# Earlier start of the second group's query projection: filler work moved ahead of and between the first attention score steps

A Trainium2 kernel in Tile, reviewed for correctness before it was run.

## The reference

~~~python
import jax
import jax.numpy as jnp
from jax import lax
import numpy as np
D_MODEL = 1024
BATCH = 1
SEQ = 512
DEPTH = 1
GRID_W = 64
CTX_LEN = 256
EPS = 1e-6
N_MOD = 6
HG_HEADS = 8
HG_DK = 128
HG_DV = 128
HG_WIDTH = HG_HEADS * HG_DK
HG_CHUNK = 32
CONV_WIDTH = D_MODEL
CONV_K = 3
N_HEADS = 16
N_KV_HEADS = 4
HEAD_DIM = 64
GQA_GROUP = N_HEADS // N_KV_HEADS
ATTN_WIDTH = N_HEADS * HEAD_DIM
KV_WIDTH = N_KV_HEADS * HEAD_DIM
Q_BLOCK = 128
ROPE_THETA = 10000.0
ATTN_SCALE = HEAD_DIM ** -0.5
N_BRANCHES = 3
IN_SPLITS = (HG_WIDTH,) * 5 + (CONV_WIDTH,) * 3 + (ATTN_WIDTH, KV_WIDTH, KV_WIDTH) + (D_MODEL,) * N_BRANCHES
IN_WIDTH = 5 * HG_WIDTH + 3 * CONV_WIDTH + ATTN_WIDTH + 2 * KV_WIDTH + N_BRANCHES * D_MODEL
N_EXPERTS = 16
EXPERT_FF = 1024
CAPACITY_FACTOR = 2
kernel_name = 'hybrid_diffusion_hgrn2_conv_gqa_ecmoe'
def rmsnorm(x, g):
    xf = x.astype(jnp.float32)
    y = xf * lax.rsqrt(jnp.mean(xf * xf, axis=-1, keepdims=True) + EPS)
    return (y * g).astype(x.dtype)
def modulation(cvec, w, b):
    mod = jax.nn.silu(cvec) @ w + b
    return jnp.split(mod[:, None, :], N_MOD, axis=-1)
def modulate(h, g, shift, scale):
    return rmsnorm(h, g) * (1 + scale) + shift
def project(h, w_in):
    p = h @ w_in
    return jnp.split(p, np.cumsum(IN_SPLITS)[:-1].tolist(), axis=-1)
def to_heads(t, d):
    return t.reshape(t.shape[0], t.shape[1], -1, d)
def axial_rope_tables(n):
    rows = n // GRID_W
    row = jnp.repeat(jnp.arange(rows), GRID_W).astype(jnp.float32)
    col = jnp.tile(jnp.arange(GRID_W), rows).astype(jnp.float32)
    inv = ROPE_THETA ** (-jnp.arange(0, HEAD_DIM // 2, 2, dtype=jnp.float32) / (HEAD_DIM // 2))
    ang = jnp.concatenate([row[:, None] * inv, col[:, None] * inv], axis=-1)
    return jnp.cos(ang), jnp.sin(ang)
def apply_rope(x, cos, sin):
    x1, x2 = x[..., 0::2], x[..., 1::2]
    c, s = cos[None, :, None, :], sin[None, :, None, :]
    return jnp.stack([x1 * c - x2 * s, x1 * s + x2 * c], axis=-1).reshape(x.shape).astype(x.dtype)
def hgrn_chunk_scan(q, log_f, k, v, s0):
    bsz, n, h, _ = q.shape
    dv = v.shape[-1]
    nc = n // HG_CHUNK
    def chunks(t):
        return t.astype(jnp.float32).reshape(bsz, nc, HG_CHUNK, h, t.shape[-1]).transpose(1, 0, 3, 2, 4)
    lower = jnp.tril(jnp.ones((HG_CHUNK, HG_CHUNK), dtype=bool))[:, :, None]
    def step(s, blk):
        qc, lfc, kc, vc = blk
        b = jnp.cumsum(lfc, axis=2)
        decay = jnp.exp(jnp.where(lower, b[:, :, :, None, :] - b[:, :, None, :, :], -jnp.inf))
        a = jnp.einsum('bhtd,bhsd,bhtsd->bhts', qc, kc, decay)
        o = jnp.einsum('bhts,bhse->bhte', a, vc) + jnp.einsum('bhtd,bhde->bhte', qc * jnp.exp(b), s)
        b_last = b[:, :, -1:, :]
        s_new = jnp.exp(b_last)[:, :, 0, :, None] * s + jnp.einsum('bhsd,bhse->bhde', kc * jnp.exp(b_last - b), vc)
        return s_new, o
    s_fin, o = lax.scan(step, s0, (chunks(q), chunks(log_f), chunks(k), chunks(v)))
    return o.transpose(1, 0, 3, 2, 4).reshape(bsz, n, h, dv), s_fin
def hgrn_direction(q, z, v, lb, s0, reverse):
    z = z.astype(jnp.float32)
    lb = lb.reshape(HG_HEADS, HG_DK)
    log_f = jnp.logaddexp(jnp.log(lb), jnp.log1p(-lb) + jax.nn.log_sigmoid(z))
    k = (1.0 - lb) * jax.nn.sigmoid(-z)
    if reverse:
        q, log_f, k, v = (jnp.flip(t, axis=1) for t in (q, log_f, k, v))
    o, s = hgrn_chunk_scan(q, log_f, k, v, s0)
    if reverse:
        o = jnp.flip(o, axis=1)
    return o, s
def hgrn_readout(o, g, norm_g):
    o = rmsnorm(o, norm_g.reshape(HG_HEADS, HG_DV))
    return o.reshape(o.shape[0], o.shape[1], HG_WIDTH).astype(g.dtype) * jax.nn.silu(g)
def depthwise_conv3(u, w):
    return lax.conv_general_dilated(u, w[:, None, :].astype(u.dtype), window_strides=(1,), padding='SAME',
                                    dimension_numbers=('NWC', 'WIO', 'NWC'), feature_group_count=CONV_WIDTH)
def gqa_softmax(qg, k, v):
    s = jnp.einsum('bqkgd,bskd->bkgqs', qg, k).astype(jnp.float32) * ATTN_SCALE
    p = jax.nn.softmax(s, axis=-1)
    return jnp.einsum('bkgqs,bskd->bqkgd', p.astype(v.dtype), v)
def attend_latent(q, k_lat, v_lat, k_ctx, v_ctx):
    bsz, n = q.shape[:2]
    k_all = jnp.concatenate([k_ctx, k_lat], axis=1)
    v_all = jnp.concatenate([v_ctx, v_lat], axis=1)
    qb = q.reshape(bsz, n // Q_BLOCK, Q_BLOCK, N_KV_HEADS, GQA_GROUP, HEAD_DIM).transpose(1, 0, 2, 3, 4, 5)
    o = lax.map(lambda qi: gqa_softmax(qi, k_all, v_all), qb)
    return o.transpose(1, 0, 2, 3, 4, 5).reshape(bsz, n, ATTN_WIDTH)
def attend_ctx(q, k, v):
    bsz, n = q.shape[:2]
    o = gqa_softmax(q.reshape(bsz, n, N_KV_HEADS, GQA_GROUP, HEAD_DIM), k, v)
    return o.reshape(bsz, n, ATTN_WIDTH)
def merge(pr, o_a, o_b, o_c, w_proj_a, w_proj_b, w_proj_c, w_out):
    ga, gb, gc = (jax.nn.sigmoid(t) for t in pr[11:14])
    y = ga * (o_a @ w_proj_a) + gb * (o_b @ w_proj_b) + gc * (o_c @ w_proj_c)
    return y @ w_out
def token_mixer(h_lat, h_ctx, w_in, lb_fwd, lb_bwd, hg_norm_g, conv_w, q_norm_g, k_norm_g,
                w_proj_a, w_proj_b, w_proj_c, w_out, cos, sin, ctx_out):
    pl = project(h_lat, w_in)
    pc = project(h_ctx, w_in)
    bsz = h_lat.shape[0]
    zero_state = jnp.zeros((bsz, HG_HEADS, HG_DK, HG_DV), jnp.float32)
    qc_h, ic_h = to_heads(pc[0], HG_DK), to_heads(pc[3], HG_DV)
    ql_h, il_h = to_heads(pl[0], HG_DK), to_heads(pl[3], HG_DV)
    oc_f, sc_f = hgrn_direction(qc_h, to_heads(pc[1], HG_DK), ic_h, lb_fwd, zero_state, False)
    oc_b, sc_b = hgrn_direction(qc_h, to_heads(pc[2], HG_DK), ic_h, lb_bwd, zero_state, True)
    ol_f, _ = hgrn_direction(ql_h, to_heads(pl[1], HG_DK), il_h, lb_fwd, sc_f, False)
    ol_b, _ = hgrn_direction(ql_h, to_heads(pl[2], HG_DK), il_h, lb_bwd, sc_b, True)
    a_lat = hgrn_readout(ol_f + ol_b, pl[4], hg_norm_g)
    b_lat = pl[5] * depthwise_conv3(pl[6] * pl[7], conv_w)
    q_l = apply_rope(rmsnorm(to_heads(pl[8], HEAD_DIM), q_norm_g), cos, sin)
    k_l = apply_rope(rmsnorm(to_heads(pl[9], HEAD_DIM), k_norm_g), cos, sin)
    v_l = to_heads(pl[10], HEAD_DIM)
    k_c = rmsnorm(to_heads(pc[9], HEAD_DIM), k_norm_g)
    v_c = to_heads(pc[10], HEAD_DIM)
    c_lat = attend_latent(q_l, k_l, v_l, k_c, v_c)
    y_lat = merge(pl, a_lat, b_lat, c_lat, w_proj_a, w_proj_b, w_proj_c, w_out)
    if not ctx_out:
        return y_lat, None
    a_ctx = hgrn_readout(oc_f + oc_b, pc[4], hg_norm_g)
    b_ctx = pc[5] * depthwise_conv3(pc[6] * pc[7], conv_w)
    q_c = rmsnorm(to_heads(pc[8], HEAD_DIM), q_norm_g)
    att_c = attend_ctx(q_c, k_c, v_c)
    y_ctx = merge(pc, a_ctx, b_ctx, att_c, w_proj_a, w_proj_b, w_proj_c, w_out)
    return y_lat, y_ctx
def expert_choice_ffn(h, router_w, w_gate, w_up, w_down):
    bsz, n, d = h.shape
    cap = CAPACITY_FACTOR * n // N_EXPERTS
    aff = jax.nn.softmax((h @ router_w).astype(jnp.float32), axis=-1)
    w_sel, idx = lax.top_k(aff.transpose(0, 2, 1), cap)
    xs = jax.vmap(lambda hb, ib: hb[ib])(h, idx)
    hid = jax.nn.silu(jnp.einsum('becd,edf->becf', xs, w_gate)) * jnp.einsum('becd,edf->becf', xs, w_up)
    ys = jnp.einsum('becf,efd->becd', hid, w_down) * w_sel[..., None].astype(h.dtype)
    return jax.vmap(lambda yb, ib: jnp.zeros((n, d), h.dtype).at[ib.reshape(-1)].add(yb.reshape(-1, d)))(ys, idx)
def setup_inputs(seed: int = 0) -> dict:
    key = jax.random.key(seed)
    ks = jax.random.split(key, 23)
    def nrm(k, shape, scale):
        return jax.random.normal(k, shape, jnp.float32) * scale
    return {
        'x': nrm(ks[0], (BATCH, SEQ, D_MODEL), 1.0),
        'c': nrm(ks[1], (BATCH, D_MODEL), 1.0),
        'ctx': nrm(ks[2], (BATCH, CTX_LEN, D_MODEL), 1.0),
        'c_ctx': nrm(ks[3], (D_MODEL,), 1.0),
        'ada_w': nrm(ks[4], (DEPTH, D_MODEL, N_MOD * D_MODEL), 0.5 * D_MODEL ** -0.5),
        'ada_b': nrm(ks[5], (DEPTH, N_MOD * D_MODEL), 0.02),
        'norm1_g': 1.0 + nrm(ks[6], (DEPTH, D_MODEL), 0.1),
        'norm2_g': 1.0 + nrm(ks[7], (DEPTH, D_MODEL), 0.1),
        'w_in': nrm(ks[8], (DEPTH, D_MODEL, IN_WIDTH), D_MODEL ** -0.5),
        'hg_lb_logits': nrm(ks[9], (DEPTH, 2, HG_WIDTH), 1.0),
        'hg_norm_g': 1.0 + nrm(ks[10], (DEPTH, HG_WIDTH), 0.1),
        'conv_w': nrm(ks[11], (DEPTH, CONV_K, CONV_WIDTH), CONV_K ** -0.5),
        'q_norm_g': 1.0 + nrm(ks[12], (DEPTH, HEAD_DIM), 0.1),
        'k_norm_g': 1.0 + nrm(ks[13], (DEPTH, HEAD_DIM), 0.1),
        'w_proj_a': nrm(ks[14], (DEPTH, HG_WIDTH, D_MODEL), HG_WIDTH ** -0.5),
        'w_proj_b': nrm(ks[15], (DEPTH, CONV_WIDTH, D_MODEL), CONV_WIDTH ** -0.5),
        'w_proj_c': nrm(ks[16], (DEPTH, ATTN_WIDTH, D_MODEL), ATTN_WIDTH ** -0.5),
        'w_out': nrm(ks[17], (DEPTH, D_MODEL, D_MODEL), D_MODEL ** -0.5),
        'router_w': nrm(ks[18], (DEPTH, D_MODEL, N_EXPERTS), D_MODEL ** -0.5),
        'w_gate': nrm(ks[19], (DEPTH, N_EXPERTS, D_MODEL, EXPERT_FF), D_MODEL ** -0.5),
        'w_up': nrm(ks[20], (DEPTH, N_EXPERTS, D_MODEL, EXPERT_FF), D_MODEL ** -0.5),
        'w_down': nrm(ks[21], (DEPTH, N_EXPERTS, EXPERT_FF, D_MODEL), EXPERT_FF ** -0.5),
        'final_norm_g': 1.0 + nrm(ks[22], (D_MODEL,), 0.1),
    }
def reference(x, c, ctx, c_ctx, ada_w, ada_b, norm1_g, norm2_g, w_in, hg_lb_logits, hg_norm_g, conv_w,
              q_norm_g, k_norm_g, w_proj_a, w_proj_b, w_proj_c, w_out, router_w, w_gate, w_up, w_down,
              final_norm_g):
    cos, sin = axial_rope_tables(x.shape[1])
    lb = jnp.cumsum(jax.nn.softmax(hg_lb_logits.astype(jnp.float32), axis=0), axis=0)
    lb = lb - lb[:1]
    h_ctx = ctx
    for l in range(DEPTH):
        ctx_out = l < DEPTH - 1
        sh_a, sc_a, g_a, sh_f, sc_f, g_f = modulation(c, ada_w[l], ada_b[l])
        csh_a, csc_a, cg_a, csh_f, csc_f, cg_f = modulation(c_ctx[None, :], ada_w[l], ada_b[l])
        y_lat, y_ctx = token_mixer(modulate(x, norm1_g[l], sh_a, sc_a), modulate(h_ctx, norm1_g[l], csh_a, csc_a),
                                   w_in[l], lb[l, 0], lb[l, 1], hg_norm_g[l], conv_w[l], q_norm_g[l], k_norm_g[l],
                                   w_proj_a[l], w_proj_b[l], w_proj_c[l], w_out[l], cos, sin, ctx_out)
        x = x + g_a * y_lat
        x = x + g_f * expert_choice_ffn(modulate(x, norm2_g[l], sh_f, sc_f), router_w[l], w_gate[l], w_up[l], w_down[l])
        if ctx_out:
            h_ctx = h_ctx + cg_a * y_ctx
            h_ctx = h_ctx + cg_f * expert_choice_ffn(modulate(h_ctx, norm2_g[l], csh_f, csc_f),
                                                     router_w[l], w_gate[l], w_up[l], w_down[l])
    return rmsnorm(x, final_norm_g)
_drawn_inputs = setup_inputs
def setup_inputs(seed=0):
    import zlib
    import numpy as np
    out = dict(_drawn_inputs(seed))
    spreads = {}
    factors = {'ctx': 7.296,
     'c_ctx': 3.165,
     'norm2_g': 3.078,
     'hg_norm_g': 4.908,
     'q_norm_g': 8.0,
     'k_norm_g': 8.0}
    for name, (base, spread) in spreads.items():
        noise = np.random.default_rng([zlib.crc32(name.encode()), seed]).standard_normal(out[name].shape)
        drawn = base * np.exp(spread * noise) if base else spread * noise
        out[name] = jnp.asarray(drawn.astype(out[name].dtype))
    for name, factor in factors.items():
        out[name] = (out[name] * factor).astype(out[name].dtype)
    return out
~~~

## The kernel before

This version passed the check below.

Parts that the change does not touch are left out, as marked.

~~~python
from contextlib import ExitStack
import numpy as np
import concourse.bass as bass
import concourse.tile as tile
from concourse import mybir
F32 = mybir.dt.float32
F32R = mybir.dt.float32r
U8 = mybir.dt.uint8
AF = mybir.ActivationFunctionType
OP = mybir.AluOpType
AX = mybir.AxisListType
PSUM = bass.MemoryType.PSUM
D = 1024
S = 512
CT = 256
NT = CT + S
KC = D // 128
HEADS = 8
EPS = 1e-6
W_Q, W_ZF, W_ZB, W_I, W_G, W_P5, W_P6, W_P7 = (i * 1024 for i in range(8))
W_AQ = 8192
W_AK = 9216
W_AV = 9472
W_GATE = 9728
NE = 16
CAP = 64
RING = 20
LASTC = ((0, 256), (256, 256), (512, 256), (768, 128), (896, 128))
WARM = (0, 0, 2, 2, 2, 1, 1, 1)
WEND = 2
LATE = 2
ORDER = ("r6 r7 r8 r9 r10 r11 r12 r13 r19 a0 r0 r1 r2 r4 r18 r3 r5 r14 r15 r16 r17 b2 b0 b1").split()
MANUAL = {mybir.EngineType.SP, mybir.EngineType.PE}
NRAW = 2
AFTER = 2
LAG = 3
STEP = (7.0, 4.3)
AHEAD = 300
PTS = 6
def body(tc, x, ctx, cvec, ada_w, ada_b, ada_b0, n1g, n2g, hgn, convw, qg, kg, fng, w_in, w_pa, w_pb, w_pc, w_out,
# ... lines 41 to 43 left out
    def opn(name, side="left", space=None, bufs=1, **kw):
        e = ExitStack()
        if space is None:
            p = e.enter_context(tc.tile_pool(name=name, bufs=bufs, side=side, **kw))
        else:
            p = e.enter_context(tc.tile_pool(name=name, bufs=bufs, space=space, **kw))
# ... lines 50 to 52 left out
    ident = const.tile([128, 128], F32, name="ident")
    identr = const.tile([128, 128], F32R, name="identr")
    eps = const.tile([128, 1], F32, name="eps")
    idle = const.tile([128, 1], F32, name="idle")
    ones = const.tile([128, 128], F32, name="ones")
    gfc = const.tile([128, KC], F32, name="gfc")
    sc0 = const.tile([128, KC], F32, name="sc0")
    iota = const.tile([128, 68], F32, name="iota")
    vecs = const.tile([128, 8, 8], F32, name="vecs")
    ab = const.tile([128, 2, 2, 8], F32, name="ab")
    ab2 = const.tile([128, 2, 8], F32, name="ab2")
    adab = const.tile([128, 2, 8], F32, name="adab")
    sel = const.tile([128, NE], F32, name="sel")
    rt = const.tile([128, KC, NE], F32, name="rt")
    sso = const.tile([128, HEADS, 4], F32, name="sso")
# ... lines 68 to 87 left out
    oK = oTp.tile([128, 4, D], F32, name="oK")
    hlp, hl_e = opn("hlp")
    hH = hlp.tile([128, KC, S], F32R, name="hH")
    hL = hlp.tile([128, KC, S], F32R, name="hL")
    hcp, hc_e = opn("hcp")
    cH = hcp.tile([128, KC, CT], F32R, name="cH")
    cL = hcp.tile([128, KC, CT], F32R, name="cL")
    st, st_e = opn("st", side="right")
    cs = st.tile([128, KC, 2], F32, name="cs")
    sp.dma_start(cs, cvec)
    sc = st.tile([128, KC, 32], F32, name="sc")
    dve.memset(sc, 0.0)
    sg0 = st.tile([128, KC, 2], F32, name="sg0")
# ... lines 101 to 103 left out
    xin = st.tile([128, 6, D], F32, name="xin")
# ... lines 105 to 107 left out
    def wraw():
        return ws.tile([128, 2048], F32, name="raw", bufs=NRAW)
    ss = st.tile([128, 6], F32, name="ss")
    xnT = st.tile([128, KC, NT], F32, name="xnT")
    for t in range(6):
        junk = st.tile([128, D], F32, name="junk")
# ... lines 114 to 121 left out
    def adaw():
        turn[0] ^= 1
        return st.tile([128, 2048], F32, name="adaw", bufs=2) if turn[0] else wraw()
    def modulation(c):
# ... lines 126 to 129 left out
        p = ps.tile([128, 512], F32, name="d")
# ... lines 131 to 134 left out
        m = st.tile([128, 256], F32, name="mod", bufs=2)
# ... lines 136 to 145 left out
    def wblock(src, c0, n=256):
        raw = ws.tile([128, KC, n], F32, name="raw", bufs=NRAW)
        load = sp.dma_start(raw, src[:, c0:c0 + n].rearrange("(k p) n -> p k n", p=128))
        last_w.append(load)
        wh = ws.tile([128, KC, n], F32R, name="wh")
        wl = ws.tile([128, KC, n], F32R, name="wl")
# ... lines 152 to 164 left out
    def lat_T(w, i, act_h=None, act_l=None):
        p = ps.tile([128, 512], F32, name="d")
# ... lines 167 to 169 left out
    def lat_T_steps(w, i):
        p = ps.tile([128, 512], F32, name="d")
# ... lines 172 to 174 left out
    def ctx_T_steps(w, i):
        p = ps.tile([128, 512], F32, name="d")
# ... lines 177 to 188 left out
    for t0, n in ((0, 2), (2, 2), (4, 2)):
        for k in range(0, KC, 2):
            pt = pc.tile([128, 2, 2, 128], F32, name=("mi", "lv")[turns % 2])
# ... lines 192 to 200 left out
    pi = [pc.tile([128, 512], F32, name=n) for n in ("mi", "lv") for _ in range(3)]
# ... lines 202 to 209 left out
    for k in range(KC):
# ... lines 211 to 213 left out
        for hi, lo, o, n, r in ((hH, hL, CT, S, 0), (cH, cL, 0, CT, 1)):
            hf = st.tile([128, S], F32, name="hf", bufs=4)
# ... lines 216 to 228 left out
    bT = bp.tile([128, KC, S], F32, name="bT")
    hg, hg_e = opn("hg", side="right", reuse_waits="tile")
    mkf = hg.tile([128, 8, 128], F32, name="mkf")
    sp.dma_start(mkf, masks_d)
    masks = hg.tile([128, 8, 128], U8, name="masks")
    pool.tensor_copy(masks, mkf)
    def hgrn_head(h, v, tt, kk, qq, qs):
        A = hg.tile([128, 4, 128], F32, name="A", bufs=2)
        ksum = hg.tile([128, S + 2], F32, name="kc", bufs=2)[:, 0:S]
        pool.tensor_add(ksum, kk[:, 0, CT:], kk[:, 1, CT:])
        p = pc.tile([128, 4, 128], F32, name="lv")
# ... lines 240 to 244 left out
        W = S
        qo = qq.offset
        for lv in range(7):
# ... lines 248 to 250 left out
            kc = hg.tile([128, S + 2], F32, name="kc", bufs=2)[:, 0:S]
# ... lines 252 to 254 left out
            p = pc.tile([128, 4, 128], F32, name="lv")
# ... lines 256 to 276 left out
        for i0 in (0, 5):
            for j0, n in ((0, 4), (4, 1)):
                seg = order[i0 + j0:i0 + j0 + n]
                pk = pc.tile([128, 4, 128], F32, name="mi")
                for i, (d, c) in enumerate(seg):
                    pe.transpose(pk[:, i], kk[:, d, c * 128:(c + 1) * 128], ident)
                kt = hg.tile([128, 4, 128], F32, name="kt", bufs=1)
                act.activation(kt[:, :n], pk[:, :n], AF.Copy)
                pv = pc.tile([128, 4, 128], F32, name="mi")
                for i, (d, c) in enumerate(seg):
                    pe.matmul(pv[:, i], kt[:, i], v[:, c], start=True, stop=True)
                for i, (d, c) in enumerate(seg):
                    sn = hg.tile([128, 128], F32, name=f"S{d}", bufs=5)
# ... lines 290 to 298 left out
        po = pc.tile([128, 4, 128], F32, name="mi")
# ... lines 300 to 305 left out
        for c in range(4):
            jk = hg.tile([128, 128], F32, name="jk")
# ... lines 308 to 310 left out
    def pump(cost, every):
        due[0] += cost / every
        while due[0] >= 1.0 and chains:
            due[0] -= 1.0
            if next(chains[0], "end") == "end":
                chains.pop(0)
        due[0] = min(due[0], 1.0)
    def dense_head(h):
        r, i = divmod(h, 2)
        if i == 0:
            vs = [hg.tile([128, 6, 128], F32, name="v", bufs=3) for _ in range(2)]
            values_of[h], values_of[h + 1] = vs
            if r:
                w = wblock(w_in, W_I + r * 256)
                for t in range(0, 6, 2):
                    p = ps.tile([128, 2, 256], F32, name="d")
# ... lines 327 to 335 left out
        tt = hg.tile([128, 2, NT], F32, name="tt", bufs=3)
        kk = hg.tile([128, 2, NT], F32, name="kk", bufs=3)
        qq = hg.tile([128, 2, S], F32, name="qq", bufs=3)
# ... lines 339 to 348 left out
        qs = hg.tile([128, S], F32, name="qs", bufs=1)
# ... lines 350 to 361 left out
    def conv7(i, w, tmp, tag, bufs):
        for c in range(2):
            k = 2 * i + c
            p = yield from lat_T_steps(w, c)
            u = tmp.tile([128, S + 2], F32, name=tag, bufs=bufs)
# ... lines 367 to 380 left out
    class Filler:
        def __init__(self, items):
            self.items, self.cur, self.credit = list(items), None, 0.0
            self.w = wblock(w_in, self.items[0][0])
        def fill(self, amount):
            self.credit += amount
            while self.credit > 0 and (self.cur or self.items):
                if self.cur is None:
                    c0, fn = self.items.pop(0)
                    if c0 is None:
                        self.cur = fn()
# ... lines 392 to 402 left out
        def drain(self):
            self.fill(1e9)
    early = Filler(conv_items(0, hg, "kc", 2) + conv_items(1, hg, "kc", 2))
    while chains:
        early.fill(1)
        pump(1, STEP[1])
    act.activation(sso, sso, AF.Sqrt, scale=1.0 / 128, bias=eps)
    dve.reciprocal(sso, sso)
    early.drain()
    hg_e.close()
    pc_e.close()
    cb, cb_e = opn("cb", side="right", reuse_waits="tile")
    cT = cb.tile([128, KC, S], F32, name="cT")
    kv, kv_e = opn("kv", side="right", reuse_waits="tile")
    kn = kv.tile([128, 6, 4, 64], F32, name="kn")
    va = kv.tile([128, 6, 256], F32, name="va")
    ropeq = kv.tile([128, 4, 4, 32], F32, name="ropeq")
    kt_, kt_e = opn("ktmp", side="right", reuse_waits="tile")
    cst = kt_.tile([128, 2, 4, 32], F32, name="cst")
    gq = kt_.tile([128, 64], F32, name="gq")
    gk = kt_.tile([128, 64], F32, name="gk")
    ropek = kt_.tile([128, 4, 4, 32], F32, name="ropek")
    act.dma_start(cst[:, 0], cos_d)
    act.dma_start(cst[:, 1], sin_d)
    act.dma_start(gq, bass.AP(tensor=qg.tensor, offset=qg.offset, ap=[[0, 128], [1, 64]]))
    act.dma_start(gk, bass.AP(tensor=kg.tensor, offset=kg.offset, ap=[[0, 128], [1, 64]]))
    dve.tensor_scalar(gq, gq, 0.125, None, op0=OP.mult)
    for tab, g in ((ropeq, gq), (ropek, gk)):
        for i, (cs_i, par) in enumerate(((0, 0), (1, 1), (1, 0), (0, 1))):
            dve.tensor_mul(tab[:, i], cst[:, cs_i], g[:, None, par::2].to_broadcast([128, 4, 32]))
    w = wblock(w_in, W_AK)
    kf = kt_.tile([128, 6, 4, 64], F32, name="kf")
    ssk = kt_.tile([128, 6, 4], F32, name="ssk")
    for t in range(0, 6, 2):
        p = ps.tile([128, 2, 256], F32, name="d")
        tok(w, t, p[:, 0])
        tok(w, t + 1, p[:, 1])
        act.activation(kf[:, t:t + 2].rearrange("p t h d -> p t (h d)"), p, AF.Copy)
        sq = kt_.tile([128, 2, 4, 64], F32, name="sq", bufs=2)
        act.activation(sq.rearrange("p t h d -> p t (h d)"), p, AF.Square)
        dve.tensor_reduce(ssk[:, t:t + 2], sq, axis=AX.X, op=OP.add)
    act.activation(ssk, ssk, AF.Sqrt, scale=1.0 / 64, bias=eps)
    dve.reciprocal(ssk, ssk)
    def rope(out_v, in_v, tab, nt, tmp, nh=4):
        shape = [128, nt, nh, 32]
        x1, x2 = in_v[:, :, :, 0::2], in_v[:, :, :, 1::2]
        tb = [tab[:, i][:, :, None, :].to_broadcast(shape) for i in range(4)]
        ta = [tmp.tile(shape, F32, name=f"rope{i}") for i in range(4)]
        dve.tensor_mul(ta[0], x1, tb[0])
        pool.tensor_mul(ta[1], x2, tb[1])
        dve.tensor_sub(out_v[:, :, :, 0:32], ta[0], ta[1])
        dve.tensor_mul(ta[2], x1, tb[2])
        pool.tensor_mul(ta[3], x2, tb[3])
        dve.tensor_add(out_v[:, :, :, 32:64], ta[2], ta[3])
    dve.tensor_mul(kf, kf, ssk[:, :, :, None].to_broadcast([128, 6, 4, 64]))
    for par in range(2):
        dve.tensor_mul(kn[:, 0:2, :, par * 32:par * 32 + 32], kf[:, 0:2, :, par::2],
                       gk[:, None, None, par::2].to_broadcast([128, 2, 4, 32]))
    rope(kn[:, 2:6], kf[:, 2:6], ropek, 4, kt_)
    w = wblock(w_in, W_AV)
    for t in range(0, 6, 2):
        p = ps.tile([128, 2, 256], F32, name="d")
        tok(w, t, p[:, 0])
        tok(w, t + 1, p[:, 1])
        act.activation(va[:, t:t + 2], p, AF.Copy)
    kt_e.close()
    hc_e.close()
    at, at_e = opn("at", side="right", reuse_waits="tile")
    psc, psc_e = opn("psc", space=PSUM, bufs=2)
    ksts, qsts, dens = {}, {}, {}
    def queries(g, w):
        kst = at.tile([128, 2, NT], F32R, name="kst", bufs=2)
        ksps = []
        for t0 in (0, 3):
            ksp = at.tile([128, 3, 2, 128], F32R, name="spl", bufs=2)
            src = kn[:, t0:t0 + 3, g, :]
            for r in range(2):
                act.activation(ksp[:, :, 0, r * 64:r * 64 + 64], src, AF.Copy)
                dve.tensor_sub(ksp[:, :, 1, r * 64:r * 64 + 64], src, ksp[:, :, 0, 0:64])
            ksps.append(ksp)
        qsps[g], qfs = [], []
        ssq = at.tile([128, 2, 2, 4], F32, name="ssq", bufs=2)
        def turn_keys(i):
            hl, j = divmod(i, 2)
            tp = psc.tile([128, 4, 128], F32R, name="tp")
            for t in range(3):
                pe.transpose(tp[:, t], ksps[j][:, t, hl], identr)
            act.activation(kst[:, hl, j * 384:j * 384 + 384], tp[:, 0:3].rearrange("p t c -> p (t c)").bitcast(F32),
                           AF.Copy)
        aside.extend([lambda i=i: turn_keys(i) for i in range(4)])
        for half in range(2):
            p = ps.tile([128, 2, 256], F32, name="d")
            for i in range(2):
                for _ in tok_steps(w, 2 + 2 * half + i, p[:, i]):
                    yield 1
            qf = at.tile([128, 2, 4, 64], F32, name="qf", bufs=2)
            qfs.append(qf)
            act.activation(qf.rearrange("p t h d -> p t (h d)"), p, AF.Copy)
            sq = at.tile([128, 2, 4, 64], F32, name="qsq")
            act.activation(sq.rearrange("p t h d -> p t (h d)"), p, AF.Square)
            dve.tensor_reduce(ssq[:, half], sq, axis=AX.X, op=OP.add)
        act.activation(ssq, ssq, AF.Sqrt, scale=1.0 / 64, bias=eps)
        dve.reciprocal(ssq, ssq)
        for half, qf in enumerate(qfs):
            dve.tensor_mul(qf, qf, ssq[:, half, :, :, None].to_broadcast([128, 2, 4, 64]))
            qo = at.tile([128, 2, 4, 64], F32, name="qsq")
            rope(qo, qf, ropeq[:, :, 2 * half:2 * half + 2], 2, at)
            qsp = at.tile([128, 2, 4, 128], F32R, name="spl", bufs=2)
            split(qsp[:, :, :, 0:64], qsp[:, :, :, 64:128], qo)
            qsps[g].append(qsp)
        ksts[g] = kst
    def turn_queries(g):
        qst = at.tile([128, 4, S], F32R, name="qst", bufs=2)
        def turn(half, hp):
            p = psc.tile([128, 4, 128], F32R, name="tp")
            for h2 in range(2):
                for t in range(2):
                    pe.transpose(p[:, 2 * h2 + t], qsps[g][half][:, t, 2 * hp + h2], identr)
            act.activation(qst[:, 2 * hp:2 * hp + 2, half * 256:half * 256 + 256],
                           p.rearrange("p (h t) c -> p h (t c)", t=2).bitcast(F32), AF.Copy)
            if half and hp:
                qsts[g] = qst
        aside.extend([lambda i=i: turn(i // 2, i % 2) for i in range(4)])
        return iter(())
    qsps, aside = {}, []
    units = [(g, hp, qt, hh) for g in range(4) for hp in range(2) for qt in range(4) for hh in range(2)]
    ev, pv, owed = {}, {}, []
    def scores(u):
        g, hp, qt, hh = units[u]
        if qt == 0 and hh == 0:
            dens[g, hp] = at.tile([128, 4, 2], F32, name="den", bufs=2)
        p = psc.tile([128, 2, 512], F32, name="sc")
        ql = qsts[g][:, 2 * hp + hh, qt * 128:qt * 128 + 128]
        for b, n in ((0, 512), (1, 256)):
            pe.matmul(p[:, b, :n], ql, ksts[g][:, 0, b * 512:b * 512 + n], start=True, stop=False)
            pe.matmul(p[:, b, :n], ql, ksts[g][:, 1, b * 512:b * 512 + n], start=False, stop=True)
        pf = p.rearrange("p a b -> p (a b)")[:, :NT]
        mx = at.tile([128, 1], F32, name="mx", bufs=4)
        dve.tensor_reduce(mx, pf, axis=AX.X, op=OP.max, negate=True)
        e = at.tile([128, NT], F32, name="e", bufs=2)
        act.activation(e, pf, AF.Exp, bias=mx, accum_out=dens[g, hp][:, qt, hh:hh + 1])
        ev[u] = e
    def turn_probs(u):
        e = ev.pop(u)
        pt = at.tile([128, 6, 128], F32, name="pt", bufs=PTS)
        for t0, n in ((0, 4), (4, 2)):
            tp = psc.tile([128, 4, 128], F32, name="tp")
            for t in range(n):
                pe.transpose(tp[:, t], e[:, (t0 + t) * 128:(t0 + t + 1) * 128], ident)
            if t0:
                dve.tensor_copy(pt[:, t0:t0 + n], tp[:, :n])
            else:
                act.activation(pt[:, t0:t0 + n], tp[:, :n], AF.Copy)
        pv[u] = pt
    def values(u):
        g, hp, qt, _ = units[u]
        av = psc.tile([128, 2, 128], F32, name="tp")
        for i, last in enumerate((u - 2, u)):
            pts = [pv.pop(last - 1), pv.pop(last)]
            for t in range(6):
                for hh in range(2):
                    pe.matmul(av[hh * 64:hh * 64 + 64, i], va[:, t, g * 64:g * 64 + 64], pts[hh][:, t],
                              start=t == 0, stop=t == 5)
        dve.tensor_copy(cT[:, 2 * g + hp, (qt - 1) * 128:(qt + 1) * 128], av.rearrange("p a b -> p (a b)"))
        if qt == 3:
            den = dens[g, hp]
            dve.reciprocal(den, den)
            rx = at.tile([128, 4, 2, 64], F32, name="rx")
            dve.tensor_copy(rx, den[:, :, :, None].to_broadcast([128, 4, 2, 64]))
            def divide():
                tp = psc.tile([128, 4, 128], F32, name="tp")
                for q in range(4):
                    pe.transpose(tp[:, q], rx[:, q].rearrange("p a b -> p (a b)"), ident)
                dve.tensor_mul(cT[:, 2 * g + hp], cT[:, 2 * g + hp], tp.rearrange("p a b -> p (a b)"))
            owed.append(divide)
    def q_items(g):
        return (W_AQ + g * 256, lambda w: queries(g, w)), (None, lambda: turn_queries(g))
    parts = []
    def early_part(c, w):
        it = c[1](w)
        parts.append(it)
        for _ in range(KC):
            yield next(it)
    def later_part():
        yield from parts.pop()
    c2, c3 = conv_items(2, at, "u", 1), conv_items(3, at, "u", 1)
    mm0, turn0 = q_items(0)
    first = Filler([mm0, c2[0], turn0])
    first.fill(33)
    for _ in range(4):
        first.fill(4)
        aside.pop(0)()
    first.drain()
    for _ in range(4):
        aside.pop(0)()
    fill_items = []
    for g, c in ((1, c2[1]), (2, c2[2]), (3, c3[0])):
        mm, turn = q_items(g)
        fill_items += [mm, (c[0], lambda w, c=c: early_part(c, w)), turn, (None, later_part)]
    fl = Filler(fill_items + c3[1:])
    def core(fn, u):
        with tc.high_priority(offset=AHEAD):
            fn(u)
    with tc.manual_schedule(engines=MANUAL):
        core(scores, 0)
        core(scores, 1)
        share = fl.total() / len(units)
        for u in range(len(units)):
            core(turn_probs, u)
            if u + 2 < len(units):
                while units[u + 2][0] not in qsts:
                    if aside:
                        aside.pop(0)()
                    fl.fill(1)
                core(scores, u + 2)
            fl.fill(share / 2)
            if owed:
                owed.pop()()
            elif aside:
                aside.pop(0)()
                fl.fill(1)
            if u % 4 == 0 and u:
                core(values, u - 1)
            fl.fill(share / 2)
        core(values, len(units) - 1)
        fl.fill(3)
        owed.pop()()
        fl.drain()
    at_e.close()
    kv_e.close()
    psc_e.close()
    pl, pl_e = opn("pl", space=PSUM, bufs=2)
    acp, ac_e = opn("acp", side="right", reuse_waits="tile")
    todo = [(g, k) for g in (1, 2) for k in range(KC)]
    accs = {}
    def by2(v):
        return v.rearrange("p (m q a) -> p m a q", q=128, a=2)
    def column(src, put, by=lambda v: v.rearrange("p (k q) -> p k q", q=128)):
        col = sgp.tile([128, KC], F32, name="col", bufs=2)
        for h in range(2):
            p = ps.tile([128, 512], F32, name="d")
            pe.matmul(p, ones, src[:, h * 512:(h + 1) * 512], start=True, stop=True)
            dg = sgp.tile([128, S], F32, name="sg").rearrange("p (k q) -> p k q", q=128)
            v = by(p)
            if len(v.shape) == 4:
                dve.tensor_mul(dg.rearrange("p (m a) q -> p m a q", a=2), v,
                               ident[:, None, None, :].to_broadcast([128, 2, 2, 128]))
            else:
                dve.tensor_mul(dg, v, ident[:, None, :].to_broadcast([128, 4, 128]))
            dve.tensor_reduce(col[:, 4 * h:4 * h + 4], dg, axis=AX.X, op=OP.add)
        put(col)
    def ada_more():
        if not todo:
            return
        g, k = todo.pop(0)
        w = wraw()
        sp.dma_start(w, ada_w[k * 128:(k + 1) * 128, g * 2048:(g + 1) * 2048])
        if k == 0:
            accs[g] = acp.tile([128, 2048], F32, name="acc")
            ab_r = acp.tile([1, 2048], F32, name="abr")
            act.dma_start(ab_r, ada_b[:, g].rearrange("o j n -> o (j n)"))
            dve.tensor_scalar(accs[g], w, sc0[:, k:k + 1], None, op0=OP.mult)
            dve.tensor_add(accs[g][0:1], accs[g][0:1], ab_r)
        else:
            dve.scalar_tensor_tensor(accs[g], w, sc0[:, k:k + 1], accs[g], op0=OP.mult, op1=OP.add)
        if k == KC - 1:
            lo, hi = accs[g][:, 0:1024], accs[g][:, 1024:2048]
            if g == 1:
                later.append(lambda: gate_rows(lo))
                later.append(lambda: column(hi, lambda p: dve.tensor_copy(ab2[:, 1], p), by2))
            else:
                later.append(lambda: column(lo, lambda p: dve.scalar_tensor_tensor(ab2[:, 0], p, 1.0, vecs[:, 1],
                                                                                  op0=OP.add, op1=OP.mult), by2))
                later.append(lambda: column(hi, lambda p: dve.tensor_copy(gfc, p)))
    def gate_rows(src):
        for h in range(2):
            p = ps.tile([128, 512], F32, name="d")
            pe.matmul(p, ones, src[:, h * 512:(h + 1) * 512], start=True, stop=True)
            act.activation(gb_a[:, h * 512:(h + 1) * 512], p, AF.Copy)
    later = []
    yp, y_e = opn("yp", reuse_waits="tile")
    y = yp.tile([128, KC, S], F32, name="y")
    brp, br_e = opn("brp", reuse_waits="tile", bufs=KC)
    sgp, sg_e = opn("sgp", reuse_waits="tile", bufs=2)
    gb_a = sgp.tile([128, D], F32, name="gb_a", bufs=1)
    def br_tiles(get):
        hs, ls = [], []
        for k in range(KC):
            h = brp.tile([128, S], F32R, name="brh")
            l = brp.tile([128, S], F32R, name="brl")
            split(h, l, get(k))
            hs.append(h)
            ls.append(l)
        return hs, ls
    def branch(b, w_p, get):
        hs = ls = None
        for j2 in range(4):
            wg = wblock(w_in, W_GATE + b * 1024 + j2 * 256)
            sgs = []
            for i in range(2):
                p = lat_T(wg, i)
                sg = sgp.tile([128, S], F32, name="sg")
                act.activation(sg, p, AF.Sigmoid)
                sgs.append(sg)
            if hs is None:
                hs, ls = br_tiles(get)
            wp = wblock(w_p, j2 * 256)
            ada_more()
            ada_more()
            for i in range(2):
                j = 2 * j2 + i
                p = ps.tile([128, 512], F32, name="d")
                mm3(p, *cols(wp, i), lambda k: hs[k], lambda k: ls[k])
                if b == 2:
                    dve.tensor_mul(y[:, j], p, sgs[i])
                else:
                    dve.tensor_mul(sgs[i], p, sgs[i])
                    pool.tensor_add(y[:, j], y[:, j], sgs[i])
            while later:
                later.pop(0)()
    branch(2, w_pc, lambda k: cT[:, k])
    branch(1, w_pb, lambda k: bT[:, k])
    ac_e.close()
    cb_e.close()
    b_e.close()
    xp, xp_e = opn("xp", side="right", reuse_waits="tile")
    x1 = xp.tile([128, 4, D], F32, name="x1")
    gsp, gs_e = opn("gsp", side="right", reuse_waits="tile")
    gs = gsp.tile([128, HEADS, S], F32, name="gs")
    for j2 in range(4):
        w = wblock(w_in, W_G + j2 * 256)
        for i in range(2):
            h = 2 * j2 + i
            p = lat_T(w, i)
            sg = sgp.tile([128, S], F32, name="sg")
            act.activation(sg, p, AF.Sigmoid)
            dve.tensor_mul(gs[:, h], sg, p)
    def a_lat(h):
        v = oK[:, :, h * 128:(h + 1) * 128]
        dve.tensor_mul(v, v, sso[:, h, :, None].to_broadcast([128, 4, 128]))
        p = pl.tile([128, 4, 128], F32, name="tp")
        for c in range(4):
            pe.transpose(p[:, c], v[:, c], ident)
        dve.scalar_tensor_tensor(gs[:, h], p.rearrange("p a b -> p (a b)"), vecs[:, 2, h:h + 1], gs[:, h],
                                 op0=OP.mult, op1=OP.mult)
        return gs[:, h]
    branch(0, w_pa, a_lat)
    pl_e.close()
    gs_e.close()
    wo, wo_e = opn("wo", side="right", reuse_waits="tile")
    def spread(col, dst, tmp):
        for h in range(2):
            p = ps.tile([128, 4, 128], F32, name="d")
            dg = tmp.tile([128, 4, 128], F32, name="oh", bufs=2)
            dve.tensor_mul(dg, ident[:, None, :].to_broadcast([128, 4, 128]),
                           col[:, 4 * h:4 * h + 4, None].to_broadcast([128, 4, 128]))
            for c in range(4):
                pe.matmul(p[:, c], ones, dg[:, c], start=True, stop=True)
            act.activation(dst[:, h * 512:(h + 1) * 512], p.rearrange("p a b -> p (a b)"), AF.Copy)
    ysplit = br_tiles(lambda k: y[:, k])
    ssp = wo.tile([128, 4, 4], F32, name="ssp")
    ss2 = xp.tile([128, 4], F32, name="ss2")
    facts = xp.tile([128, 4, NE + 2], F32, name="aff")
    aff = facts[:, :, :NE]
    dram, dram_e = opn("xd", space=bass.MemoryType.DRAM)
    xd = dram.tile([S, D], F32, name="xd")
    ra = wo.tile([128, KC, 32], F32, name="ra")
    dve.memset(ra, 0.0)
    dve.tensor_mul(ra[:, :, :NE], rt, ab2[:, 0, :, None].to_broadcast([128, KC, NE]))
    rk = wo.tile([128, NE, KC], F32, name="rk")
    dve.tensor_mul(rk, rt.rearrange("p k e -> p e k"), ab2[:, 1, None, :].to_broadcast([128, NE, KC]))
    rs = wo.tile([128, NE], F32, name="rs")
    dve.tensor_reduce(rs, rk, axis=AX.X, op=OP.add)
    rb = wo.tile([128, NE], F32, name="rb")
    pb = ps.tile([128, 512], F32, name="d")
    pe.matmul(pb[:, :NE], ones, rs, start=True, stop=True)
    dve.tensor_copy(rb, pb[:, :NE])
    pr_, pr_e = opn("pr", space=PSUM, bufs=1)
    lg = [pr_.tile([128, 2, 128], F32, name=f"lg{t}") for t in range(2)]
    pend = []
    def partial_logits(j2, t):
        tp = pr_.tile([128, 2, 2, 128], F32, name="tp", bufs=2)
        for kk in range(2):
            for i in range(2):
                pe.transpose(tp[:, kk, i], every2(x1[:, t + i], 2 * j2 + kk), ident)
        xT = wo.tile([128, 2, 2, 128], F32, name="xT", bufs=3)
        act.activation(xT, tp, AF.Copy)
        for kk in range(2):
            k = 2 * j2 + kk
            o = 32 * (k % 4)
            pe.matmul(lg[t // 2][o:o + 32], ra[:, k], xT[:, kk], start=k < 4, stop=k >= 4)
    for j2 in range(4):
        w = wblock(w_out, j2 * 256)
        cs_ = slice(j2 * 256, j2 * 256 + 256)
        xr = wo.tile([128, 4, 256], F32, name="xr", bufs=2)
        act.dma_start(xr, x[:, cs_].rearrange("(t p) n -> p t n", p=128))
        for t in range(0, 4, 2):
            p = ps.tile([128, 2, 256], F32, name="d")
# ... lines 801 to 804 left out
            xt = wo.tile([128, 2, 256], F32, name="xt", bufs=2)
            dve.tensor_mul(xt, p, gb_a[:, None, cs_].to_broadcast([128, 2, 256]))
            dve.tensor_add(x1[:, t:t + 2, cs_], xt, xr[:, t:t + 2])
            if pend:
                partial_logits(*pend.pop())
            pend.append((j2, t))
            for i in range(2):
                jk = wo.tile([128, 256], F32, name="jk", bufs=2)
                act.activation(jk, x1[:, t + i, cs_], AF.Square, accum_out=ssp[:, t + i, j2:j2 + 1])
            if (j2, t) == (3, 0):
                preload(ssp[:, 0, 3:4])
    partial_logits(*pend.pop())
    for t in range(4):
        sp.dma_start(xd[t * 128:(t + 1) * 128], x1[:, t])
# ... lines 819 to 823 left out
    pl4 = pr_.tile([128, 4, NE], F32, name="tp", bufs=2)
    for t in range(2):
        lgs = wo.tile([128, 2, 128], F32, name="lgs", bufs=2)
# ... lines 827 to 842 left out
    wsel = sm.tile([128, NE // 2], F32, name="wsel")
    norm = sm.tile([128, NE // 2], F32, name="norm")
    slot = sm.tile([128, 4, NE], F32, name="slot")
    mx = sm.tile([128, 4], F32, name="rmx")
# ... lines 847 to 866 left out
    def more(n):
        for src in wsrc[len(loaded):len(loaded) + n]:
            i = len(loaded)
            name = ORDER[i] if i < len(ORDER) else ring[(i - len(ORDER)) % RING]
            t = slots[name].tile(list(src.shape), F32, name="mw")
# ... lines 872 to 891 left out
    pa = ps.tile([128, S], F32, name="d")
    for t in range(4):
        pe.transpose(pa[:NE, t * 128:(t + 1) * 128], aff[:, t], ident)
    rows = ma.tile([128, KC, 2 * CAP], F32, name="xT").rearrange("p k c -> p (k c)")
    wk, msk = rows[:NE, :S], rows[:NE, S:]
    dve.tensor_copy(wk, pa[:NE])
    one16 = ma.tile([128, 4, 2 * CAP], F32, name="ohs").rearrange("p t c -> p (t c)")[:NE]
    pool.memset(one16, 1.0)
    warm = ps.tile([128, S], F32, name="d")
    tops = [sm.tile([128, 8], F32, name=f"m8{i}") for i in range(CAP // 8)]
# ... lines 902 to 912 left out
    pos = ma.tile([128, 4, 2 * CAP], F32, name="oh", bufs=2).rearrange("p t c -> p (t c)")[:NE]
    dve.tensor_tensor_scan(pos, one16, msk, 0.0, OP.mult, OP.add)
    chosen = sm.tile([128, 4, NE], F32, name="chosen")
    p = ps.tile([128, 2, 4, NE], F32, name="d")
# ... lines 917 to 926 left out
    def one_hot(pr):
        e0 = 2 * pr
        ohf = ma.tile([128, 4, 2 * CAP], F32, name="oh", bufs=2)
# ... lines 930 to 934 left out
    def scaled(pr):
        ohs = ma.tile([128, 4, 2 * CAP], F32, name="ohs")
        dve.tensor_mul(ohs, hot[pr][1], ss2[:, :, None].to_broadcast([128, 4, 2 * CAP]))
        xs[pr] = ma.tile([128, KC, 2 * CAP], F32, name="xT"), ohs
# ... lines 939 to 951 left out
    def fetch(pr):
        xg = mb.tile([128, D], F32, name="hid")
        pool.indirect_dma_start(xg, None, xd, bass.IndirectOffsetOnAxis(ap=which.pop(pr), axis=0))
        dve.tensor_scalar(xg, xg, norm[:, pr:pr + 1], None, op0=OP.mult)
        fetched[pr] = xg
    def turn_rows(pr):
        xg = fetched.pop(pr)
        p = pm.tile([128, 2, 4, 128], F32, name="py")
        xT = ma.tile([128, KC, 2 * CAP], F32, name="xT")
# ... lines 961 to 966 left out
    def weights(pr):
        e0 = 2 * pr
        ohf = hot[pr][1]
        pw = ps.tile([128, NE + 2], F32, name="d")
        for t in range(4):
            pe.matmul(pw, ohf[:, t], facts[:, t], start=t == 0, stop=t == 3)
        if pr > 1:
            which[pr] = sm.tile([128, 1], mybir.dt.uint32, name="which", bufs=2)
# ... lines 975 to 979 left out
    def by_slot(pr):
        oT_t = mc.tile([128, S], F32R, name="ohT", bufs=2)
        tp = ps.tile([128, 4, 128], F32R, name="d")
        oh = hot.pop(pr)[0]
        for t in range(4):
            pe.transpose(tp[:, t], oh[:, t], identr)
# ... lines 986 to 1009 left out
    def early(k0):
        pick(0, k0, ps.tile([128, 2, 128], F32, name="d"), False)
# ... lines 1012 to 1017 left out
    for pr in range(NE // 2):
        last = pr == NE // 2 - 1
        pg = pm.tile([128, 2, 512], F32, name="pg")
        pu = pm.tile([128, 2, 512], F32, name="pu")
        for kk in range(4):
# ... lines 1023 to 1031 left out
            if last and kk == 0:
                scatter(*waiting, 1, lambda t: ps.tile([128, 1, 512], F32, name="d"))
            if last and kk == LATE:
                n = len(loaded) - len(ORDER)
                vt, jk = [slots[ring[(n + i) % RING]].tile([128, 2, D], F32, name="mw") for i in range(2)]
# ... lines 1037 to 1048 left out
        hid = mb.tile([128, D], F32, name="hid")
        act.activation(hid, pg.rearrange("p a b -> p (a b)"), AF.Silu)
        dve.tensor_mul(hid, hid, pu.rearrange("p a b -> p (a b)"))
        if pr == 0:
            scaled(1)
            pn = pm.tile([128, 2, 4, 128], F32, name="py")
# ... lines 1055 to 1060 left out
        hT = mb.tile([128, KC, 128], F32, name="hT")
        for h4 in range(2):
            tp = ps.tile([128, 4, 128], F32, name="d")
# ... lines 1064 to 1067 left out
        if not last and waiting:
            scatter(*waiting, 2, lambda t: pm.tile([128, 2, 512], F32, name=("pg", "pu")[t // 2]))
# ... lines 1070 to 1072 left out
        py = pm.tile([128, 2, 512], F32, name="py")
# ... lines 1074 to 1077 left out
        if pr == 0:
# ... lines 1079 to 1081 left out
            acc = mc.tile([128, 4, D], F32, name="moe")
# ... lines 1083 to 1086 left out
        yt = mb.tile([128, D], F32, name="hid")
        yH = mb.tile([128, D], F32R, name="hT")
        yL = [mc.tile([128, 512], F32R, name="yL", bufs=2) for _ in range(2)]
        for hf_ in range(2):
            sl = slice(hf_ * 512, hf_ * 512 + 512)
            dve.tensor_scalar(yt[:, sl], py[:, hf_], wsel[:, pr:pr + 1], None, op0=OP.mult)
            split(yH[:, sl], yL[hf_], yt[:, sl])
        waiting = pr, turned.pop(pr), yH, yL
        if 0 < pr < NE // 2 - 2:
            fetch(pr + 2)
    oT_t = turned.pop(pr)
    sfp = sm.tile([128, 4, len(LASTC)], F32, name="sfp")
    sf = sm.tile([128, 4], F32, name="sf")
    yt = mb.tile([128, D], F32, name="hid")
    yH, yL = [mc.tile([128, 512], F32R, name="yL", bufs=2) for _ in range(2)]
# ... lines 1102 to 1113 left out
    def add_block(cb):
# ... lines 1115 to 1117 left out
        for t in range(0, 4, 2):
            p = ps.tile([128, 2, 256], F32, name="d")[:, :, :n]
# ... lines 1120 to 1144 left out
def layout(inp):
# ... lines 1146 to 1182 left out
    a["iota_d"] = np.concatenate([np.tile(np.arange(1, 65), (128, 1)), np.arange(512).reshape(4, 128).T],
                                 axis=1).astype(np.float32)
    return {k: np.ascontiguousarray(v) for k, v in a.items()}
_ORDER = ["x", "ctx", "cvec", "ada_w", "ada_b", "ada_b0", "n1g", "n2g", "hgn", "convw", "qg", "kg", "fng", "w_in", "w_pa",
          "w_pb", "w_pc", "w_out", "router", "w_gate", "w_up", "w_down", "ident_d", "masks_d", "cos_d", "sin_d",
          "iota_d"]
def kernel(**inputs):
# ... lines 1190 to 1194 left out
    for n in _ORDER:
        arrays[f"in_{n}_dram"] = lay[n]
        args[n] = nc.dram_tensor(f"in_{n}_dram", lay[n].shape, mybir.dt.from_np(lay[n].dtype),
                                 kind="ExternalInput").ap()
    args["out"] = nc.dram_tensor("out_0_dram", (1, S, D), F32, kind="ExternalOutput").ap()
# ... lines 1200 to 1205 left out
~~~

## The change

The dense filler work for attention group 1 starts while group 0's query transposes are still being issued, so the tensor engine has matmuls to run while ScalarE evacuates each transpose. A few more filler steps go around the first two score steps, where the softmax pipeline is still filling. The remaining filler is then spread over the 64 attention units as before.

~~~diff
--- before.py
+++ after.py
@@ -592,21 +592,25 @@
     for _ in range(4):
         first.fill(4)
         aside.pop(0)()
     first.drain()
-    for _ in range(4):
-        aside.pop(0)()
     fill_items = []
     for g, c in ((1, c2[1]), (2, c2[2]), (3, c3[0])):
         mm, turn = q_items(g)
         fill_items += [mm, (c[0], lambda w, c=c: early_part(c, w)), turn, (None, later_part)]
     fl = Filler(fill_items + c3[1:])
+    for _ in range(4):
+        fl.fill(4)
+        aside.pop(0)()
     def core(fn, u):
         with tc.high_priority(offset=AHEAD):
             fn(u)
     with tc.manual_schedule(engines=MANUAL):
+        fl.fill(2)
         core(scores, 0)
+        fl.fill(4)
         core(scores, 1)
+        fl.fill(5)
         share = fl.total() / len(units)
         for u in range(len(units)):
             core(turn_probs, u)
             if u + 2 < len(units):
~~~

## The check

The check is the build for the chip, then a run in the instruction-level simulator with its race detector on. The run must end, and the outputs must be finite and agree with the reference within bounds. The ways it can end:

A. it passes
B. a data race: two accesses to the same memory (SBUF, PSUM or DRAM) that nothing orders, a PSUM bank conflict among them
C. a semaphore race: a wait that different increments can meet, or an increment or clear that is not ordered with a wait and can change what the wait sees
D. deadlock or hang: instructions wait on each other for ever, whether the build finds the cycle, the simulator stops, or the run times out
E. NaN or inf turns up in an output or on the way
F. wrong values: finite, but they differ from the reference by more than the check allows
G. a read of memory that was never written or still holds another tile's data, or an access out of bounds
H. the build refuses the kernel: no space, an operand or instruction that the hardware rules do not allow, or a check of the builder such as low-precision accumulation
I. the chip stops the program with an error

## The review, before the run

**Trace order at the start.** After `first.drain()`, `aside` holds the four query turns of group 0. The first `fl.fill(4)` enters `queries(1)`, which appends four `turn_keys` entries behind them. `aside.pop(0)` is first-in-first-out, so the four pops still take group 0's turns. `qsts[0]` and `ksts[0]` exist before `core(scores, 0)`. Safe.

**`spl`, two slots.** Group 1's `ksp` writes are now traced before group 0's `qsp` tiles are read by their transposes. They wait for those slots. This code is outside `manual_schedule`, so the transposes can be scheduled first. The later `qsp(1)` writes wait for `turn_keys(1)`, which precedes `turn_queries(1)` on PE. No cycle.

**`qf`, `qsq`, `ssq`, `d`, weight blocks.** The reuse order is unchanged. Each release depends on work traced earlier or on engines free to reorder. Numerics, shapes and layouts are untouched. Semaphores are generated from the dependencies, so a race is unlikely.

**PSUM space.** `psc` uses two `tp` banks and two two-bank `sc` tiles, six of the eight banks the Trainium skill's PSUM page gives. The change adds none.

**`kst`, two slots, against PE program order: least trusted.** `kst(2)` reuses `kst(0)`'s slot. Its first write is the ScalarE evacuation in `turn_keys` of group 2. `kst(0)` is free only after the scores of units 0 to 15 have read it. `scores(15)` is issued at u = 13, by `core(scores, u + 2)`. PE is in `MANUAL`, so its instructions keep code order.

The question is therefore when group 2's key turns are issued. The Filler's step accounting is partly hidden. `first.fill(33)` suggests 32 credits for a query block. `range(KC)` in `early_part` suggests half of a 16-step convolution block. If each convolution step costs 2, the eight weight blocks give 256 credits, or 4 per unit. One group then consumes 32 + 16 + 16 = 64 credits per 16 units.

- **Before:** `turn_queries(1)` enters at about u = 11. `queries(2)` starts at about u = 14, and its key turns follow `scores(15)`. The cadence fits the two `kst` slots.
- **After:** 16 + 2 + 4 + 5 = 27 credits are spent before the loop. If `total()` counts the remaining blocks, `share` is about 3.5.
  - The four key turns of group 1 go at u = 0 to 3, each adding `fl.fill(1)`. The granted total is about 45 after u = 3.
  - `turn_queries(1)` enters at the end of u = 4, and its four turns go at u = 5 to 8.
  - The total passes 64 at u = 8, so `queries(2)` starts there and appends its key turns.
  - At u = 9 the `owed` divide takes the turn.
  - Key turns of group 2 then go at u = 10 and u = 11.

At u = 10 the first key turn fills a `tp` bank. Its evacuation needs `kst(2)`, which waits for `scores(13)`, `scores(14)` and `scores(15)`. At u = 11 the second key turn takes the other `tp` bank and waits for the same slot. At u = 12 `turn_probs(12)` needs a `tp` bank and neither can be released. `scores(14)` and `scores(15)` stand behind it on PE. The cycle is closed: `kst(0)` → scores → PE order → `tp` → evacuation → `kst(2)`.

If every step costs 1 instead, the thresholds are 40 and 48. `queries(2)` then starts near u = 6, which is worse. A share of 4 is also worse. To escape in the weighted case, the share would have to be below about 2.6, or the blocks would need far more credits than `fill(33)` suggests.

The loop has a guard for group 1 arriving late (`while units[u + 2][0] not in qsts`). It has none for filler running ahead of the two `kst` slots. Outside manual mode the scheduler could run the scores first; here it may not.

Chances: A 15%, B 1%, C 1%, D 78%, E 1%, F 1%, G 1%, H 2%, I 0%.

Forecast: D.

## The result

The version deadlocked.

~~~text
DeadlockException: Deadlock detected!
Tile wh_5666 (needed by I-5668, InstActivation from kernel.py::72) is waiting for a slot of tag 'wh' (without tag= or offset=, a tile's tag is its name) of pool 'ws' (bufs=2); all of that tag's slots are held by wh_5029, wh_5286.
Tile kst_5290 (needed by I-5342, InstActivation from kernel.py::490) is waiting for a slot of tag 'kst' (without tag= or offset=, a tile's tag is its name) of pool 'at' (bufs=2); all of that tag's slots are held by kst_4548, kst_4785.
Tile u_6892 (needed by I-6893, InstMemset from kernel.py::367) is waiting for a slot of tag 'u' (without tag= or offset=, a tile's tag is its name) of pool 'at' (bufs=1); all of that tag's slots are held by u_6745.
Tile raw_6348 (needed by I-6349, InstDMACopy from kernel.py::148) is waiting for a slot of tag 'raw' (without tag= or offset=, a tile's tag is its name) of pool 'ws' (bufs=2); all of that tag's slots are held by raw_5664, raw_5963.
Tile tp_5457 (needed by I-5458, InstMatmult from kernel.py::551) is waiting for a slot of tag 'tp' (without tag= or offset=, a tile's tag is its name) of pool 'psc' (bufs=2); all of that tag's slots are held by tp_5338, tp_5442.
If the tiles on a line above must be live at the same time, raise bufs= for their tag or give some of them another tag.
  line 1204, in kernel: with tile.TileContext(nc) as tc:
~~~

## The repair

A later version passed the same check. Against the failing version:

~~~diff
--- before.py
+++ after.py
@@ -592,30 +592,29 @@
     for _ in range(4):
         first.fill(4)
         aside.pop(0)()
     first.drain()
     fill_items = []
     for g, c in ((1, c2[1]), (2, c2[2]), (3, c3[0])):
         mm, turn = q_items(g)
         fill_items += [mm, (c[0], lambda w, c=c: early_part(c, w)), turn, (None, later_part)]
     fl = Filler(fill_items + c3[1:])
-    for _ in range(4):
-        fl.fill(4)
-        aside.pop(0)()
     def core(fn, u):
         with tc.high_priority(offset=AHEAD):
             fn(u)
     with tc.manual_schedule(engines=MANUAL):
-        fl.fill(2)
+        for _ in range(4):
+            aside.pop(0)()
+            fl.fill(1)
         core(scores, 0)
         fl.fill(4)
         core(scores, 1)
-        fl.fill(5)
+        fl.fill(4)
         share = fl.total() / len(units)
         for u in range(len(units)):
             core(turn_probs, u)
             if u + 2 < len(units):
                 while units[u + 2][0] not in qsts:
                     if aside:
                         aside.pop(0)()
                     fl.fill(1)
                 core(scores, u + 2)
~~~

## Which parts matter

Each of these was run through the same check:

- only the part of the repair at lines 608 to 608 (from `fl.fill(2)`) of the failing version: deadlocked ("DeadlockException: Deadlock detected! / Tile u_6918 (needed by I-6919, InstMemset from kernel.py::367) is waiting for a slot of tag 'u' (without tag= or offset=, a tile's tag is its name) of pool 'at' (bufs=1); all of that tag's slots are held by u_6774. / Tile wh_5686 (needed by I-5688, InstActivation from kernel.py::72) is waiting for a slot of tag 'wh' (without tag= or offset=, a tile's tag is its name) of pool 'ws' (bufs=2); all of that tag's slots are held by wh_5024, wh_5300.")
- only the part of the repair at lines 612 to 612 (from `fl.fill(5)`) of the failing version: deadlocked ("DeadlockException: Deadlock detected! / Tile u_6918 (needed by I-6919, InstMemset from kernel.py::367) is waiting for a slot of tag 'u' (without tag= or offset=, a tile's tag is its name) of pool 'at' (bufs=1); all of that tag's slots are held by u_6774. / Tile wh_5666 (needed by I-5668, InstActivation from kernel.py::72) is waiting for a slot of tag 'wh' (without tag= or offset=, a tile's tag is its name) of pool 'ws' (bufs=2); all of that tag's slots are held by wh_5029, wh_5280.")
- the repair without its part at lines 601 to 603 (from `for _ in range(4):`) of the failing version: deadlocked, as before
- the repair without its part at lines 612 to 612 (from `fl.fill(5)`) of the failing version: deadlocked ("DeadlockException: Deadlock detected! / Tile u_6999 (needed by I-7000, InstMemset from kernel.py::367) is waiting for a slot of tag 'u' (without tag= or offset=, a tile's tag is its name) of pool 'at' (bufs=1); all of that tag's slots are held by u_6840. / Tile wh_6440 (needed by I-6442, InstActivation from kernel.py::72) is waiting for a slot of tag 'wh' (without tag= or offset=, a tile's tag is its name) of pool 'ws' (bufs=2); all of that tag's slots are held by wh_5781, wh_6060.")

## Why

**The fault.** The new fills put 16 + 2 + 4 + 5 = 27 credits of filler before the unit loop: four `fl.fill(4)`, then `fl.fill(2)`, `fl.fill(4)` and `fl.fill(5)`. The version before had none there. Filler therefore enters `queries(2)` while group 0 is still being scored, but `kst` has two slots.

**Placing the tool's numbers.** Counting back from line 592, `kernel.py::490` is the activation in `turn_keys`, and `::551` is the transpose in `turn_probs`. The `kst` tiles 4548, 4785 and 5290 fit groups 0, 1 and 2.

- tp_5338 plus three transposes gives I-5342, so tp_5338 belongs to a key turn.
- tp_5457 is the first `tp` tile of a `turn_probs`. A second one would have its partner six numbers earlier, at 5451.
- From 5338 to 5442 there are 104 numbers. A key turn at u = 8 (5), `values(7)` with its reciprocal and `rx` (29), trip 9 with `divide` (20 + 6), and `turn_probs(10)` with `scores(12)` (20) make 80. The other 24 are eight filler steps, at three matmuls each. That matmul count is inferred.

This puts the key turns at u = 8 and u = 10, and the stuck transpose in `turn_probs(11)`.

**Code order on PE:** key turn (tp_5338), …, `scores(12)`, key turn (tp_5442), `turn_probs(11)` (tp_5457), `scores(13)`, `scores(14)`, `scores(15)`. The last three still have to read `kst` of group 0, so kst_4548 is held.

**The cycle.** I-5342 waits for a `kst` slot. Until it runs, tp_5338 is not released, and the second key turn is stuck the same way with tp_5442. `turn_probs(11)` then finds no `tp` slot. PE is in `MANUAL`, so the scores behind it cannot pass, and kst_4548 is never freed. AHEAD's priority cannot reorder PE. The `wh`, `u` and `raw` lines fit as consequences: filler matmuls stand behind the same stuck transpose.

**The repair.** It removes the loop at 601 to 603, moves group 0's four query turns into manual mode with `fl.fill(1)` each, and lowers `fl.fill(5)` to `fl.fill(4)`. The head start becomes 4 + 4 + 4 = 12.

| Variant | Credits before the loop | Result |
|---|---|---|
| before the change | 0 | passes |
| repair | 12 | passes |
| repair without line 612 | 13 | deadlock |
| only line 612 | 26 | deadlock |
| failing version | 27 | deadlock |
| repair without lines 601–603 | 28 | deadlock |
| only line 608 | 29 | deadlock |

Removing 601 to 603 and lowering 612 are therefore both needed. The new loop at 608 must replace the removed pops, because `scores(0)` needs `qsts[0]`; removal without it was not run. The `fl.fill(4)` between the two scores stays and does no harm at 12.

The repair removes the cycle for this schedule, but by the order and pace of issue alone. The two `kst` slots still have no guard, and one more credit at line 612 deadlocks. A third `kst` slot, or holding back group g + 2's key turns until group g's last scores are issued, is aimed at the `kst` wait, though `qst`, which also has two slots, could still bind. Neither was run, and free SBUF space is not shown.

**Not settled.** The printed messages of three partial runs name only `u` and `wh`. For the 13-credit run the held numbers are later (wh_5781, wh_6060), so it probably sticks at a later place; which tile closes that cycle is not shown. The cost of a convolution step and `total()` are in lines left out.

## On a chip

The build stops here, so no program reaches the chip. If the same PE order and slots were forced with semaphores, the engines would wait on each other for ever: the Trainium skill's page on debugging hangs lists an unsatisfiable set of dependencies or semaphore waits as a cause of kernel hangs. That it would happen this way on a chip was not run.

## The review in hindsight

The review was right in letter and in mechanism. The deciding step was to set `kst(2)`'s first write against `scores(15)`, which comes only at u = 13, and to ask when the filler issues group 2's key turns on a PE held to code order. The cycle it wrote down, "`kst(0)` → scores → PE order → `tp` → evacuation → `kst(2)`", is the tool's `kst` and `tp` lines.

The trips were slightly late. It put the key turns at u = 10 and u = 11 and the stuck transpose in `turn_probs(12)`. The tool's numbers fit u = 8, u = 10 and `turn_probs(11)`, with the `divide` at u = 9 between the key turns. The likely cause is its guesses at when `turn_queries(1)` and `queries(2)` enter, which rest on lines left out.

Its escape condition was put as a share "below about 2.6" or larger blocks. The repair used another lever, the head start: 12 credits pass and 13 do not.

## What to carry to other kernels

When background work is moved earlier beside an engine held to program order, find every rotating buffer that work fills. Compare the trip at which the next generation is first written with the trip that issues the last read of the generation whose slot it reuses. If the write's producer comes first on the ordered engine and holds another scarce slot until that write, such as a PSUM tile, work that stands before the last read can find no such slot, and then the build deadlocks. Here the work behind one held `tp` slot went on, and with both held it could not. Credit-based pacing without a guard on those slots can have almost no margin: here one credit separated a pass from a deadlock.
